# A change to a kernel

A Trainium2 kernel in Tile for eight cores. Each change is traced through the code before it is run; then its result is given, and at the end why.

## The inputs

From the reference program:

~~~python
D_MODEL = 1024
BATCH = 1
SEQ = 512
DEPTH = 1
CHUNK = 64
GMLP_GROUPS = 8
GMLP_GROUP_DIM = 64
GMLP_WIDTH = GMLP_GROUPS * GMLP_GROUP_DIM
GMLP_BLOCK = 128
DIFF_HEADS = 8
DIFF_QK_DIM = 64
DIFF_V_DIM = 2 * DIFF_QK_DIM
DIFF_QK_WIDTH = DIFF_HEADS * 2 * DIFF_QK_DIM
DIFF_WIDTH = DIFF_HEADS * DIFF_V_DIM
Q_BLOCK = 128
N_GROUPS = 4
EXPERTS_PER_GROUP = 8
N_EXPERTS = N_GROUPS * EXPERTS_PER_GROUP
EXPERT_TOPK = 2
EXPERT_HIDDEN = 512
DISPATCH_BLOCK = 256
ALPHA = (2.0 * DEPTH) ** 0.25
BETA = (8.0 * DEPTH) ** -0.25
LN_EPS = 1e-5
RMS_EPS = 1e-5
OFF_U = 0
OFF_V = OFF_U + GMLP_WIDTH
OFF_Q = OFF_V + GMLP_WIDTH
OFF_K = OFF_Q + DIFF_QK_WIDTH
OFF_VAL = OFF_K + DIFF_QK_WIDTH
OFF_GA = OFF_VAL + DIFF_WIDTH
OFF_GB = OFF_GA + D_MODEL
IN_WIDTH = OFF_GB + D_MODEL
kernel_name = 'hybrid_gmlp_diffattn_hmoe_deepnorm'
~~~

The reference program's inputs, by name, type and shape, before any split over the cores:

~~~text
x: bfloat16 [1, 512, 1024]
w_in: bfloat16 [1, 1024, 6144]
b_in: bfloat16 [1, 6144]
sg_ln_g: bfloat16 [1, 512]
sg_ln_b: bfloat16 [1, 512]
sg_w: bfloat16 [1, 8, 128, 128]
sg_b: bfloat16 [1, 8, 128]
w_branch_a: bfloat16 [1, 512, 1024]
lam_q1: bfloat16 [1, 64]
lam_k1: bfloat16 [1, 64]
lam_q2: bfloat16 [1, 64]
lam_k2: bfloat16 [1, 64]
subln_g: bfloat16 [1, 128]
w_branch_b: bfloat16 [1, 1024, 1024]
w_out: bfloat16 [1, 1024, 1024]
ln1_g: bfloat16 [1, 1024]
ln1_b: bfloat16 [1, 1024]
w_group: bfloat16 [1, 1024, 4]
b_group: bfloat16 [1, 4]
w_expert: bfloat16 [1, 1024, 32]
b_expert: bfloat16 [1, 32]
w_gate: bfloat16 [1, 32, 1024, 512]
w_up: bfloat16 [1, 32, 1024, 512]
w_down: bfloat16 [1, 32, 512, 1024]
ln2_g: bfloat16 [1, 1024]
ln2_b: bfloat16 [1, 1024]
~~~

## The kernel

This version passes the check below. Parts that the changes do not touch are left out, as marked.

~~~python
import math
from contextlib import ExitStack, nullcontext
import numpy as np
import concourse.bass as bass
import concourse.tile as tile
from concourse import mybir
from concourse.libnrt import (
    TRN2_NUM_CORES_PER_NODE,
    PhysicalAddress,
    get_dma_mask_from_physical,
    logical_to_physical_core_id,
)
BF = mybir.dt.bfloat16
F32 = mybir.dt.float32
AF = mybir.ActivationFunctionType
OP = mybir.AluOpType
AX = mybir.AxisListType
GROUPS = [list(range(8))]
ALPHA = 2.0 ** 0.25
ALL8 = ("core_a", "core_b", "hbm")
CAP = 64
ROWS = 32
PARTS = [(n, hf) for n in range(2) for hf in range(2)]
ARMS = 4 * TRN2_NUM_CORES_PER_NODE
def input_shard_spec():
    return {
        "sg_ln_g": (None, ALL8),
        "sg_ln_b": (None, ALL8),
# ... lines 29 to 36 left out
    }
def _split(v):
    import ml_dtypes
    hi = float(np.float32(v).astype(ml_dtypes.bfloat16))
    return hi, float(np.float32(v - hi).astype(ml_dtypes.bfloat16))
def _consts():
    p = np.arange(128)
    slopes = np.zeros((8, 128), np.float32)
    alibi = np.zeros((8, 2, 512), np.float32)
    kk = np.arange(512)
    for h in range(8):
        slope = 2.0 ** -(h + 1)
        slopes[h] = slope
        alibi[h, 0] = slope * 64 * (kk // 64)
        alibi[h, 1] = slope * (kk % 64)
    return slopes, alibi
def kernel(tc, ins, outs):
    nc = tc.nc
# ... lines 55 to 60 left out
    dep = mybir.DependencyInfo(mybir.DependencyClass.Sync, mybir.DependencyReason.DATA)
    with tc.sbuf_pool(name="sb", bufs=1) as sb, tc.sbuf_pool(name="wk", bufs=2) as wk, tc.psum_pool(
        name="ps", bufs=1
    ) as ps:
        def gbank(name):
            return ps.tile([128, 512], F32, name=name, tag="g", bufs=6)
        def tbank(name):
            return ps.tile([128, 1024], BF, name=name, tag="tp", bufs=2)
        ident = sb.tile([128, 128], BF, name="ident")
        xt = sb.tile([128, 4, 1024], BF, name="xt", tag="sA")
        x2 = x[0].rearrange("(i p) d -> p i d", p=128)
        for i in range(4):
            nc.sync.dma_start(out=xt[:, i, :], in_=x2[:, i, :])
        ones = sb.tile([128, 128], BF, name="ones")
# ... lines 75 to 80 left out
        actw = sb.tile([128, 2], F32, name="actw")
# ... lines 82 to 86 left out
        wgt = sb.tile([128, 8, 256], BF, name="wgt", tag="sD")
        wqk = sb.tile([128, 8, 2, 128], BF, name="wqk", tag="sE")
        wvv = sb.tile([128, 8, 192], BF, name="wvv", tag="sF")
        wu = sb.tile([128, 8, 64], BF, name="wu", tag="sG")
# ... lines 91 to 98 left out
        brow = sb.tile([1, 768], BF, name="brow")
# ... lines 100 to 107 left out
        rows = sb.tile([1, 704], BF, name="rows")
        roff = {}
        late = []
        off = 0
        for n, ap in (
            ("lam_q1", ins["lam_q1"][:, :]), ("lam_k1", ins["lam_k1"][:, :]),
# ... lines 114 to 117 left out
        ):
            w = ap.shape[1]
            if n in ("sg_b", "b_group", "b_expert"):
                late.append((rows[:, off : off + w], ap))
            else:
                nc.gpsimd.dma_start(out=rows[:, off : off + w], in_=ap)
            roff[n] = (off, off + w)
            off += w
        def row(a, b=None):
            return rows[:, roff[a][0] : roff[b or a][1]]
        qT = [sb.tile([66, 512], BF, name=f"qT{c}") for c in range(2)]
        kT = [sb.tile([66, 512], BF, name=f"kT{c}") for c in range(2)]
# ... lines 130 to 132 left out
        upper = sb.tile([128, 128], BF, name="upper")[:]
# ... lines 134 to 136 left out
        iota1 = sb.tile([128, 64], BF, name="iota1")[:]
# ... lines 138 to 140 left out
        same = sb.tile([128, 8, 16], BF, name="same")
# ... lines 142 to 150 left out
        above = sb.tile([128, 128], BF, name="above")
        nc.gpsimd.tensor_tensor(out=above[:], in0=samef, in1=upper, op=OP.mult)
        twos = sb.tile([64, 128], BF, name="twos")
        nc.gpsimd.memset(twos[:], float(CAP // ROWS))
        sel2 = sb.tile([2, 2, 64], BF, name="sel2")
# ... lines 156 to 160 left out
        fold = sb.tile([128, 112], BF, name="fold")
        nc.gpsimd.tensor_tensor(out=fold[:, 0:64], in0=ident[:, 0:64], in1=ident[:, 64:128], op=OP.add)
        nc.gpsimd.tensor_tensor(out=fold[:, 64:96], in0=fold[:, 0:32], in1=fold[:, 32:64], op=OP.add)
        nc.gpsimd.tensor_tensor(out=fold[:, 96:112], in0=fold[:, 64:80], in1=fold[:, 80:96], op=OP.add)
        selq = sb.tile([128, 4, 64], BF, name="selq")
        nc.gpsimd.memset(selq[:], 0.0)
        for q in range(4):
            nc.gpsimd.tensor_copy(out=selq[:, q, q * 16 : q * 16 + 16], in_=fold[:, 96:112])
        for out, in_ in late:
            nc.gpsimd.dma_start(out=out, in_=in_)
        sgw = sb.tile([128, 128], BF, name="sgw")
        nc.sync.dma_start(out=sgw[:], in_=ins["sg_w"][0, 0])
        slope = sb.tile([128, 1], F32, name="slope")
        nc.sync.dma_start(out=slope[:], in_=slope_d[bass.ds(pid, 1), :].rearrange("a p -> p a"))
        wa = sb.tile([128, 4, 128], BF, name="wa")
        wb = sb.tile([128, 2, 8, 512], BF, name="wb", tag="sH")
        wo = sb.tile([128, 2, 8, 512], BF, name="wo", tag="sI")
        sta = sb.tile([128, 8, 8], F32, name="sta")
        tgr = sb.tile([128, 8, 2, 64], BF, name="tgr")
        sgr = sb.tile([128, 4, 512], BF, name="sgr")
        yar = sb.tile([128, 8, 64], BF, name="yar")
        otr = sb.tile([128, 8, 64], BF, name="otr")
        stack = ExitStack()
        cc = stack.enter_context(
            tc.collective(replica_groups=GROUPS, shared_outs=[sta[:], tgr[:], sgr[:], otr[:], yar[:], wb[:], wo[:]], sems=7)
        )
        lnr = sb.tile([2, 4, 512], BF, name="lnr", tag="sL")
        wr = sb.tile([128, 8, 36], BF, name="wr")
        halfm = sb.tile([128, 128], F32, name="halfmt")
        DEPTH = 6
        queue = []
        def load(out, in_, size=1, depth=DEPTH):
            with tc.issue_after(queue[-1].ins) if queue else nullcontext():
                d = nc.sync.dma_start(out=out, in_=in_)
            if len(queue) >= depth:
                tc.add_manual_dep(d.ins, queue[-depth].ins.name, dep, reason="order")
            queue.extend([d] * size)
        LN = ("ln1_g", "ln1_b", "ln2_g", "ln2_b")
        load(out=wa[:], in_=ins["w_branch_a"][0].rearrange("(p k) c -> p k c", k=4))
        wgr = sb.tile([128, 2, 4, 4], BF, name="wgr")
        wer = sb.tile([128, 2, 4, 32], BF, name="wer")
# ... lines 202 to 206 left out
        def load_half(t, n, q, gate=None):
            half = ins[n][0].rearrange("(k p) c -> p k c", p=128)
            load(
                out=t[:, q, bass.ds(pid % 2 * 4, 4), :], in_=half[:, :, q * 512 : q * 512 + 512], size=4, depth=32
            )
            if gate is not None:
                tc.add_manual_dep(queue[-1].ins, gate.ins.name, dep, reason="order")
        load_half(wb, "w_branch_b", 0)
        wg_t = [sb.tile([128, 8, 512], BF, name=f"wg{e}") for e in range(4)]
        wu_t = [sb.tile([128, 8, 512], BF, name=f"wu{e}") for e in range(2)]
        wd_t = [sb.tile([128, 4, 1024], BF, name=f"wd{e}") for e in range(2)]
        def load_k(t, n, e, ks=range(8), depth=DEPTH):
            for k in ks:
                load(out=t[:, k, :], in_=ins[n][0, e, k * 128 : k * 128 + 128, :], depth=depth)
        PIECES = ((0, 512), (512, 256), (768, 256))
        def load_n(t, e, n):
            off, width = PIECES[n]
            c = slice(off, off + width)
            v = ins["w_down"][0, e].rearrange("(k p) c -> p k c", p=128)
            step = 512 // width
            for k in range(0, 4, step):
                load(out=t[:, k : k + step, c], in_=v[:, k : k + step, c])
        mhalf = sb.tile([128, 4], F32, name="mhalf")
        nc.vector.memset(mhalf[:], -0.5)
        epsr = sb.tile([1, 2, 2], F32, name="epsr")
# ... lines 232 to 235 left out
        def warm(n, data, gate=None):
            bank = gbank("warm")
            for j in range(n):
                mm = nc.tensor.matmul(bank[:, 0 : data.shape[1]], ones, data, start=True, stop=True)
                if j == 0 and gate is not None:
                    tc.add_manual_dep(mm.ins, gate.ins.name, dep, reason="order")
        warm(22, ones)
        xT = sb.tile([128, 8, 512], BF, name="xT", tag="sB")
# ... lines 244 to 250 left out
        val = sb.tile([128, 4, 128], BF, name="val")
        vg = sb.tile([128, 4, 64], F32, name="vg")
        def vals(i2):
            g = gbank(f"vv{i2}")
            for i in (2 * i2, 2 * i2 + 1):
                dst = g[:, (i % 2) * 192 : (i % 2) * 192 + 192]
                for k in range(8):
                    nc.tensor.matmul(
                        dst, xT[:, k, i * 128 : i * 128 + 128], wvv[:, k, :], start=k == 0, stop=False
                    )
                nc.tensor.matmul(dst, ones[0:1, :], brow[:, 512:704], start=False, stop=True)
            gv = g[:, 0:384].rearrange("p (i c) -> p i c", i=2)
            nc.scalar.activation(vg[:, 2 * i2 : 2 * i2 + 2, :], gv[:, :, 128:192], AF.Gelu)
            nc.vector.tensor_copy(out=val[:, 2 * i2 : 2 * i2 + 2, :], in_=gv[:, :, 0:128])
# ... lines 265 to 268 left out
        for j, off in enumerate((0, 128, 256, 384, 704)):
            w = min(128, 768 - off)
            nc.tensor.matmul(bcp[0:w, j : j + 1], brow[:, off : off + w], ones[0:1, 0:1], start=True, stop=True)
        bcol = sb.tile([128, 5], F32, name="bcol")
        nc.vector.tensor_copy(out=bcol[:, 0:4], in_=bcp[:, 0:4])
        nc.vector.tensor_copy(out=bcol[0:64, 4:5], in_=bcp[0:64, 4:5])
        bsc = sb.tile([128, 4], F32, name="bsc")
# ... lines 276 to 280 left out
        uT = sb.tile([64, 512], BF, name="uT")
# ... lines 282 to 285 left out
        lng = sb.tile([128, 2, 64], F32, name="lng")
        nc.scalar.copy(out=lng[:].rearrange("p a c -> p (a c)"), in_=mis[:, 128:256])
        st = sb.tile([128, 2, 4], F32, name="st")
        vsq = sb.tile([128, 4, 64], F32, name="vsq", tag="sM")
# ... lines 290 to 293 left out
        idl = sb.tile([128, 2, 128], BF, name="idl")
        xsel = sb.tile([128, 2, 192], BF, name="xsel")
        hsum = sb.tile([128, 64], F32, name="hsum")
        diffm = sb.tile([128, 128], F32, name="diffm")
# ... lines 298 to 313 left out
        dist = sb.tile([128, 128], F32, name="dist")
        diag = sb.tile([128, 128], BF, name="diag")
        ident_s = sb.tile([128, 128], BF, name="idents")
# ... lines 317 to 327 left out
        cc.wait_inc(cc.sems[0], inc, acquire=[sta[:]])
        lp = sb.tile([1, 2, 64], F32, name="lp")
# ... lines 330 to 332 left out
        le = sb.tile([1, 4], F32, name="le")
# ... lines 334 to 336 left out
        lr = sb.tile([1, 1], F32, name="lr")
        onef = sb.tile([1, 128], F32, name="onef")
        nc.vector.memset(onef[:], 1.0)
        sm = sb.tile([128, 8], F32, name="sm")
        nc.vector.tensor_reduce(out=sm[:], in_=sta[:].rearrange("p r f -> p f r"), axis=AX.X, op=OP.add)
        mu = sb.tile([128, 4], F32, name="mu")
        nc.vector.tensor_scalar(out=mu[:], in0=sm[:, 0:4], scalar1=1.0 / 512, scalar2=None, op0=OP.mult)
        mu2 = sb.tile([128, 4], F32, name="mu2")
        nc.vector.tensor_tensor(out=mu2[:], in0=mu[:], in1=mu[:], op=OP.mult)
        vr = sb.tile([128, 4], F32, name="vr")
# ... lines 347 to 349 left out
        rs = sb.tile([128, 4], F32, name="rs")
# ... lines 351 to 358 left out
        vn = sb.tile([128, 4, 64], F32, name="vn", tag="sN")
# ... lines 360 to 384 left out
        swT = sb.tile([128, 128], BF, name="swT")
# ... lines 386 to 392 left out
        nlam = sb.tile([128, 1], F32, name="nlam")
        with tc.issue_after(k_ins.ins):
            nc.vector.tensor_copy(out=nlam[:], in_=mis2[:, 0:1])
        subc = sb.tile([128, 1], F32, name="subc")
        nc.vector.tensor_scalar(out=subc[:], in0=mis[:, 0:1], scalar1=1.0 - lam_init, scalar2=None, op0=OP.mult)
        vn1 = sb.tile([128, 4, 64], F32, name="vn1")
# ... lines 399 to 401 left out
        vn2 = sb.tile([128, 4, 64], BF, name="vn2")
# ... lines 403 to 431 left out
        def scores(i):
            nk = (i + 1) * 128
            nm = sb.tile([128, 2], F32, name=f"nm{i}")
            l = sb.tile([128, 2], F32, name=f"l{i}")
# ... lines 436 to 448 left out
            for c in range(2):
                e = sb.tile([128, nk], BF, name=f"e{i}{c}")
# ... lines 451 to 453 left out
        def weights(i, es, l):
            nk = (i + 1) * 128
            r = sb.tile([128, 2], F32, name=f"r{i}")
            nc.vector.reciprocal(r[:], l[:])
            dg = wk.tile([128, 2, 128], BF, name="dg")
# ... lines 459 to 469 left out
            ats = wk.tile([128, 512], BF, name="ats")
# ... lines 471 to 475 left out
        oT = sb.tile([128, 512], BF, name="oT")
        r_ins = []
        def values(i, ats):
# ... lines 479 to 484 left out
            ms = sb.tile([128, 1], F32, name=f"ms{i}")
            osq = wk.tile([128, 128], F32, name="osq")
            nc.scalar.activation(osq[:], o[:, 0:128], AF.Square, scale=128.0 ** -0.5, accum_out=ms[:])
            rr = sb.tile([128, 1], F32, name=f"rr{i}")
# ... lines 489 to 491 left out
        def finish(i, o, rr, _):
            on = wk.tile([128, 128], BF, name="on")
            nc.vector.tensor_scalar(out=on[:], in0=o[:, 0:128], scalar1=rr[:], scalar2=None, op0=OP.mult)
            otp = tbank(f"otp{i}")
            t_ins = nc.tensor.transpose(otp[:, 0:128], on[:], ident)
            o_ins = nc.vector.tensor_scalar(
                out=oT[:, i * 128 : i * 128 + 128], in0=otp[:, 0:128], scalar1=subc[:], scalar2=None, op0=OP.mult
            )
            return t_ins, o_ins
        tg = sb.tile([128, 2, 512], BF, name="tg", tag="sK")
        def gates():
            for j in range(2):
                g = gbank(f"gt{j}")
                for k in range(8):
                    nc.tensor.matmul(
                        g[:], wgt[:, k, j * 128 : j * 128 + 128], xT[:, k, :], start=k == 0, stop=k == 7
                    )
                    if k == 7:
                        nc.scalar.activation(tg[:, j, :], g[:], AF.Tanh, bias=bsc[:, j : j + 1], scale=0.5)
                    yield
        gate_steps = gates()
        def gate(n):
            for _ in range(n):
                next(gate_steps, None)
# ... lines 516 to 524 left out
        for i in range(4):
            dst = gm[0:64, i * 128 : i * 128 + 128]
            nc.tensor.matmul(dst, vn2[:, i, :], swT[:], start=True, stop=False)
            nc.tensor.matmul(dst, ones[0:1, 0:64], row("sg_b"), start=False, stop=True)
        sgT = sb.tile([64, 512], BF, name="sgT")
        nc.vector.tensor_tensor(out=sgT[:], in0=uT[:], in1=gm[0:64, :], op=OP.mult)
# ... lines 531 to 533 left out
        cc.wait_inc(cc.sems[2], inc, acquire=[sgr[:]])
# ... lines 535 to 537 left out
        gate(2)
        def send_gates(j):
            return cc.remote_dma_broadcast_einops(
                tgr[:, :, j, :], tg[:, j, :], remote_sem=cc.sems[1], rearrange="R p (S f) -> S p R f"
            )
# ... lines 543 to 551 left out
        t_ins, _ = finish(2, *ov2)
        with tc.issue_after(t_ins.ins):
            ya = gbank("ya")
            for c in range(4):
                ya_mm = nc.tensor.matmul(ya[:], wa[:, c, :], sgr[:, c, :], start=c == 0, stop=c == 3)
        yas = sb.tile([128, 512], BF, name="yas")
        nc.scalar.copy(out=yas[:], in_=ya[:])
        with tc.issue_after(ya_mm.ins):
            finish(1, *ov1)
        last_o, o_ins = finish(0, *ov0)
# ... lines 562 to 564 left out
        cc.wait_inc(cc.sems[3], inc, acquire=[otr[:]])
# ... lines 566 to 568 left out
        cc.wait_inc(cc.sems[4], inc, acquire=[yar[:]])
        inc_g += send_gates(1)
        cc.wait_inc(cc.sems[1], inc_g, acquire=[tgr[:]])
        lnp = {}
        for j, n in enumerate(LN):
            g = gbank("lnb" + n)
            with tc.issue_after(last_o.ins):
                nc.tensor.matmul(g[:], sel2, lnr[:, j, :], start=True, stop=True)
            t = sb.tile([128, 512], BF, name=n + "_t")
            nc.scalar.copy(out=t[:], in_=g[:])
            lnp[n] = t
        stack.close()
        with tc.issue_after(r_ins[-1].ins):
            nc.gpsimd.tensor_copy(out=wr[:, :, 0:4], in_=wgr[:].rearrange("p h c e -> p (h c) e"))
            nc.gpsimd.tensor_copy(out=wr[:, :, 4:36], in_=wer[:].rearrange("p h c e -> p (h c) e"))
        mx = gbank("mx")
        for j in range(2):
            for hf in range(2):
                nc.tensor.matmul(
                    mx[:], xsel[:, j, 64 - hf * 64 : 192 - hf * 64],
                    xt[:, bass.ds(tpid // 2, 1), hf * 512 : hf * 512 + 512].rearrange("p a c -> p (a c)"),
                    start=j + hf == 0, stop=False, skip_group_check=True,
                )
        tgv = tgr[:].rearrange("p r j t -> p (r j t)")
        zT = sb.tile([128, 8, 64], BF, name="zT")
        z1 = sb.tile([128, 512], BF, name="z1", tag="sz0")[:]
        z2 = sb.tile([128, 512], BF, name="z2", tag="sz1")[:]
# ... lines 596 to 600 left out
        for hf in range(2):
            yb = gbank(f"yb{hf}")
            for m in range(4 * hf, 4 * hf + 4):
                for k in range(8):
# ... lines 605 to 607 left out
                    )
            sl = slice(hf * 256, hf * 256 + 256)
            with tc.issue_after(zt_ins.ins) if hf else nullcontext():
                nc.vector.scalar_tensor_tensor(
                    out=z2[:, sl], in0=tgv[:, 512 + hf * 256 : 768 + hf * 256], scalar=1.0, in1=yb[:, 0:256],
# ... lines 613 to 615 left out
        for k in range(8):
            for hf in range(2):
                nc.tensor.matmul(
                    mx[hf * 64 : hf * 64 + 64, :], zT[:, k, :], wo[:, hf, k, :],
                    start=False, stop=k == 7, skip_group_check=True,
                )
        def layer_bank(nm, n):
            pm = gbank(nm + "pm")
            nc.tensor.matmul(pm[:, 0:2], onef[:], epsr[:, n, :], start=True, stop=False, skip_group_check=True)
            return pm
        def layer_stats(bs, nm, pm, root=False):
            mv = sb.tile([128, 2], F32, name=nm + "mv")
            nc.vector.bn_aggr(out=mv[:], in_=bs[:])
            if root:
                nc.tensor.matmul(pm[:, 0:2], halfm[:], mv[:], start=False, stop=True, skip_group_check=True)
                pmean = gbank(nm + "pmean")
                nc.tensor.matmul(pmean[:, 0:1], halfm[:], mv[:, 0:1], start=True, stop=True, skip_group_check=True)
                va = sb.tile([128, 1], F32, name=nm + "va")
                rstd = sb.tile([128, 1], F32, name=nm + "rstd")
                nc.scalar.activation(va[:], pm[:, 0:1], AF.Square, bias=mv[:, 0:1], scale=-1.0)
                nc.scalar.activation(rstd[:], pm[:, 1:2], AF.Sqrt, bias=va[:])
                return pmean, rstd
            nc.tensor.matmul(pm[:, 0:2], halfm[:], mv[:], start=False, stop=True, skip_group_check=True)
            nc.tensor.matmul(pm[:, 2:3], diffm[:], mv[:, 0:1], start=True, stop=True, skip_group_check=True)
            mm = pm
            va = sb.tile([128, 1], F32, name=nm + "va")
            nc.vector.tensor_scalar(
                out=va[:], in0=pm[:, 2:3], scalar1=pm[:, 2:3], scalar2=pm[:, 1:2], op0=OP.mult, op1=OP.add
            )
            rstd = sb.tile([128, 1], F32, name=nm + "rstd")
            nc.gpsimd.tensor_tensor(out=rstd[:], in0=va[:], in1=mhalf[:, 0:1], op=OP.pow)
            return mm, rstd
        def layer_apply(s, gam, bet, out, mean, rstd, pieces, inner=False):
            t = sb.tile([128, 512], F32, name="lnt", tag="lnt")
            w = 512 // pieces
            cols = [slice(n * w, n * w + w) for n in range(pieces)]
            def centre(c):
                return nc.vector.scalar_tensor_tensor(
                    out=t[:, c], in0=s[c.start // 256][:, 0:256] if inner else s[:, c], scalar=mean[:, 0:1], in1=gam[:, c], op0=OP.subtract, op1=OP.mult
                )
            def scale(c):
                return nc.vector.scalar_tensor_tensor(
                    out=out[:, c], in0=t[:, c], scalar=rstd[:], in1=bet[:, c], op0=OP.mult, op1=OP.add
                )
            if inner:
                ahead = centre(cols[0])
                with tc.issue_after(ahead.ins):
                    nc.vector.reciprocal(rstd[:], rstd[:])
                done = scale(cols[0])
                with tc.issue_after(done.ins):
                    centre(cols[1])
                    scale(cols[1])
            else:
                for c in cols:
                    centre(c)
                for c in cols:
                    scale(c)
        hall = sb.tile([128, 4, 1024], BF, name="hall", tag="sA")
        Er = sb.tile([128, 4, 4], F32, name="Er")
        Fr = sb.tile([128, 4, 1], F32, name="Fr")
        rec = sb.tile([128, ROWS // 16, 1024], BF, name="rec")
        mostr = sb.tile([128, 8, 1], F32, name="mostr")
        cc = stack.enter_context(
            tc.collective(replica_groups=GROUPS, shared_outs=[hall[:], Er[:], Fr[:], rec[:], mostr[:]], sems=7)
        )
        hb = sb.tile([128, 512], BF, name="hb")
        pm1 = layer_bank("l1", 0)
        bs1 = sb.tile([128, 6], F32, name="bs1")
        nc.vector.bn_stats(out=bs1[:], in_=mx[:])
        mean, rstd = layer_stats(bs1, "l1", pm1)
        layer_apply(mx, lnp["ln1_g"], lnp["ln1_b"], hb, mean, rstd, 1)
        inc = 0
        for hf in range(2):
            inc += cc.remote_dma_broadcast_einops(
                hall[:, :, hf * 512 : hf * 512 + 512], hb[hf * 64 : hf * 64 + 64, :], remote_sem=cc.sems[0],
                repeat="R (q t) f -> S (R t) q f", sizes={"q": 4},
            )
        cc.wait_inc(cc.sems[0], inc, acquire=[hall[:]])
        htp = tbank("htp")
        for c in range(4):
            nc.tensor.transpose(
                htp[:, c * 128 : c * 128 + 128], hb[:].rearrange("p (j c) -> p c j", c=4)[:, c, :], ident
            )
        hT = sb.tile([128, 4, 128], BF, name="hT")
        nc.vector.tensor_copy(out=hT[:].rearrange("p c t -> p (c t)"), in_=htp[:, 0:512])
        lgp = gbank("lgp")
        for hf in range(2):
            for c in range(4):
                nc.tensor.matmul(
                    lgp[0:64, 0:36], hT[:, c, hf * 64 : hf * 64 + 64], wr[:, hf * 4 + c, :],
                    start=hf == 0 and c == 0, stop=False,
                )
        nc.tensor.matmul(lgp[0:64, 0:36], ones[0:1, 0:64], row("b_group", "b_expert"), start=False, stop=True)
        warm(6, hb[:])
        lg = lgp[0:64, 0:36]
        ngx = sb.tile([64, 1], F32, name="ngx")
        nc.vector.tensor_reduce(out=ngx[:], in_=lg[:, 0:4], axis=AX.X, op=OP.max, negate=True)
        ge = sb.tile([64, 4], F32, name="ge")
        gs = sb.tile([64, 1], F32, name="gs")
        pen = sb.tile([64, 4], F32, name="pen")
        pen_ins = nc.vector.tensor_scalar(out=pen[:], in0=lg[:, 0:4], scalar1=ngx[:], scalar2=0.0, op0=OP.add, op1=OP.is_lt)
        em = sb.tile([64, 32], F32, name="em")
# ... lines 718 to 722 left out
        tc.add_manual_dep(ge_ins.ins, em_ins.ins.name, dep, reason="order")
        nt = sb.tile([64, 1], F32, name="nt")
        nt_ins = nc.vector.tensor_reduce(out=nt[:], in_=em[:], axis=AX.X, op=OP.max, negate=True)
        ee = sb.tile([64, 32], F32, name="ee")
        ee_ins = nc.scalar.activation(ee[:], em[:], AF.Exp, bias=nt[:])
        with tc.issue_after(ee_ins.ins):
            nc.scalar.activation(actw[:, 1:2], ones[:, 0:1], AF.Silu)
        t8 = sb.tile([64, 8], F32, name="t8")
        nc.vector.max(out=t8[:], in_=em[:])
        ek = sb.tile([64, 32], F32, name="ek")
        esum = sb.tile([64, 1], F32, name="esum")
# ... lines 734 to 739 left out
        cc.wait_inc(cc.sems[1], inc, acquire=[Er[:]])
        rinv = sb.tile([64, 1], F32, name="rinv")
        with tc.issue_after(ek_ins.ins):
            nc.vector.tensor_tensor(out=rinv[:], in0=esum[:], in1=gs[:], op=OP.mult)
            w_ins = nc.vector.reciprocal(rinv[:], rinv[:])
# ... lines 745 to 747 left out
        cc.wait_inc(cc.sems[6], inc, acquire=[Fr[:]])
        goes = sb.tile([64, 8], BF, name="goes")
        with tc.issue_after(w_ins.ins):
            nc.vector.tensor_reduce(out=goes[:], in_=ek[:].rearrange("p (s e) -> p s e", e=4), axis=AX.X, op=OP.max)
            nc.vector.tensor_scalar(out=goes[:], in0=goes[:], scalar1=0.0, scalar2=None, op0=OP.is_gt)
# ... lines 753 to 755 left out
        tc.add_manual_dep(queue[first].ins, pen_ins.ins.name, dep, reason="order")
        warm(1, hb[:], ek_ins)
        mk = sb.tile([128, 4, 4], BF, name="mk")
        nc.vector.tensor_scalar(out=mk[:], in0=Er[:], scalar1=0.0, scalar2=None, op0=OP.is_gt)
        pf = gbank("pf")
        pfv = pf[:, 0:16].rearrange("p (q e) -> p q e", q=4)
        nc.tensor.matmul(pfv, upper, mk[:], start=True, stop=False)
        for q in range(3):
            nc.tensor.matmul(
                pfv[:, q + 1 :, :], ones, mk[:, q, :].unsqueeze(1).to_broadcast([128, 3 - q, 4]),
                start=False, stop=q == 2,
            )
        pos = sb.tile([128, 4, 4], BF, name="pos")
        nc.vector.scalar_tensor_tensor(out=pos[:], in0=pfv, scalar=1.0, in1=mk[:], op0=OP.add, op1=OP.mult)
        warm(2, hb[:])
        tot = gbank("tot")
        for q in range(4):
            nc.tensor.matmul(tot[:, 0:4], ones, mk[:, q, :], start=q == 0, stop=q == 3)
        nc.tensor.matmul(tot[:, 4:12], twos[:], goes[:], start=True, stop=True)
        most = sb.tile([128, 1], F32, name="most")
        nc.vector.tensor_reduce(out=most[:], in_=tot[:, 0:12], axis=AX.X, op=OP.max)
        inc = cc.remote_dma_broadcast_einops(mostr[:], most[:], remote_sem=cc.sems[5], repeat="R p f -> S p R f")
        cc.wait_inc(cc.sems[5], inc, acquire=[mostr[:]])
        P01 = sb.tile([128, 16, CAP], BF, name="P01", tag="sF")
        PW = sb.tile([128, 16, CAP], BF, name="PW", tag="sG")
        posf = pos[:].rearrange("p q e -> p (q e)")
        Wr = sb.tile([128, 4, 4], F32, name="Wr")
# ... lines 783 to 790 left out
        posx = sb.tile([128, 16], F32, name="posx")
        with tc.issue_after(p_ins.ins):
            nc.vector.scalar_tensor_tensor(
                out=posx[:].rearrange("p (q e) -> p q e", q=4), in0=pfv, scalar=1.0, in1=mk[:], op0=OP.add, op1=OP.mult
            )
        nc.gpsimd.tensor_tensor(out=Wr[:], in0=Er[:], in1=Fr[:].to_broadcast([128, 4, 4]), op=OP.mult)
        pw_ins = nc.gpsimd.tensor_tensor(
            out=PW[:], in0=P01[:], in1=Wf.unsqueeze(2).to_broadcast([128, 16, CAP]), op=OP.mult
        )
        xeT = sb.tile([128, 8, 256], BF, name="xeT", tag="sD")
# ... lines 801 to 814 left out
        NB = ROWS // 16
        come = sb.tile([128, 4], BF, name="come")
# ... lines 817 to 819 left out
        for q in range(3):
            nc.tensor.matmul(
                pu[:, q + 1 : 4], samef, come[:, q : q + 1].to_broadcast([128, 3 - q]), start=False, stop=q == 2
            )
        nc.tensor.matmul(pu[0:64, 8:16], upper[0:64, 0:64], goes[:], start=True, stop=True)
        pc = sb.tile([128, 4], BF, name="pc")
        nc.vector.scalar_tensor_tensor(out=pc[:], in0=pu[:, 0:4], scalar=1.0, in1=come[:], op0=OP.add, op1=OP.mult)
        pg = sb.tile([64, 8], BF, name="pg")
# ... lines 828 to 830 left out
        oh = sb.tile([128, 4, ROWS], BF, name="oh")
# ... lines 832 to 835 left out
        back = sb.tile([128, 4 * NB, 8, 16], BF, name="back", tag="sL")
        nc.gpsimd.tensor_tensor(
            out=back[:],
            in0=oh[:].rearrange("p q (c t) -> p (q c) t", t=16).unsqueeze(2).to_broadcast([128, 4 * NB, 8, 16]),
            in1=same[:].unsqueeze(1).to_broadcast([128, 4 * NB, 8, 16]), op=OP.mult,
        )
        og = sb.tile([64, NB, 8, 16], BF, name="og", tag="sN")
        nc.vector.tensor_tensor(
            out=og[:],
            in0=iota1[0:64, 0:ROWS].rearrange("p (c t) -> p c t", t=16).unsqueeze(2).to_broadcast([64, NB, 8, 16]),
            in1=pg[:].unsqueeze(1).unsqueeze(3).to_broadcast([64, NB, 8, 16]), op=OP.is_equal,
        )
        PT = sb.tile([128, 2, 4, 128], BF, name="PT", tag="sK")
        PB = sb.tile([128, 2, NB, 128], BF, name="PB", tag="sM")
        mine = sb.tile([128, NB, 64], BF, name="mine")
        wu23 = sb.tile([128, 2, 8, 512], BF, name="wu23", tag="sI")
        wd23 = sb.tile([128, 2, 4, 1024], BF, name="wd23", tag="sH")
# ... lines 853 to 860 left out
        ys = sb.tile([128, 2, 1024], BF, name="ys", tag="sE")
        hhs = []
        for pr in range(2):
            gp = gbank(f"gp{pr}")
            up = gbank(f"up{pr}")
            for a in range(2):
                e = 2 * pr + a
                for dstp, wt in ((gp, wg_t), (up, wu_t)):
                    for m in range(4):
                        off = (a * 4 + m) * 64
                        for k in range(8):
                            nc.tensor.matmul(
                                dstp[:, off : off + 64], wt[e][:, k, m * 128 : m * 128 + 128],
                                xeT[:, k, e * 64 : e * 64 + 64], start=k == 0, stop=k == 7,
                            )
            sl = wk.tile([128, 512], BF, name="sl")
            sl_ins = nc.scalar.activation(sl[:], gp[:], AF.Silu)
            hh = sb.tile([128, 2, 4, 64], BF, name=f"hh{pr}")
            nc.vector.tensor_tensor(out=hh[:].rearrange("p a m s -> p (a m s)"), in0=sl[:], in1=up[:], op=OP.mult)
            hhs.append(hh)
        with tc.issue_after(sl_ins.ins):
            nc.scalar.activation(actw[:, 0:1], ones[:, 0:1], AF.Sqrt)
        ptp = gbank("ptp")
        backv = back[:].rearrange("p (q c) r t -> p q (c r t)", q=4)
        for pr in range(2):
            for q in range(4):
                nc.tensor.matmul(
                    ptp[:, pr * NB * 128 : (pr + 1) * NB * 128], PWv[:, q, pr * 128 : pr * 128 + 128],
                    backv[:, q, :], start=q == 0, stop=q == 3,
                )
        nc.vector.tensor_copy(out=PB[:].rearrange("p a c t -> p (a c t)"), in_=ptp[:, 0 : 2 * NB * 128])
        ogp = tbank("ogp")
        for c in range(NB):
            nc.tensor.transpose(
                ogp[:, c * 64 : c * 64 + 64], og[:, c].rearrange("p r t -> p (r t)"), ident[0:64, 0:64]
            )
        nc.vector.tensor_copy(out=mine[:].rearrange("p c t -> p (c t)"), in_=ogp[:, 0 : NB * 64])
        mosta = sb.tile([128, 1], F32, name="mosta")
        nc.vector.tensor_reduce(out=mosta[0:1, :], in_=mostr[0:1], axis=AX.XY, op=OP.max)
        mosti = sb.tile([128, 1], mybir.dt.int32, name="mosti")
        nc.vector.tensor_copy(out=mosti[0:1, :], in_=mosta[0:1, :])
        part = sb.tile([128, 4, 1024], BF, name="part", tag="sB")
        def down(n, pr):
            off, width = PIECES[n]
            cs = slice(off, off + width)
            yp = gbank(f"yp{pr}{n}")
            for k in range(4):
                for a in range(2):
                    mm = nc.tensor.matmul(
                        yp[a * 64 : a * 64 + 64, 0:width], hhs[pr][:, a, k, :], wd_t[2 * pr + a][:, k, cs],
                        start=k == 0, stop=k == 3,
                    )
            if pr == 0:
                nc.vector.tensor_copy(out=ys[:, pr, cs], in_=yp[:, 0:width])
            else:
                nc.scalar.copy(out=ys[:, pr, cs], in_=yp[:, 0:width])
            return mm
        def combine(n):
            off, width = PIECES[n]
            cs = slice(off, off + width)
            for q in range(NB):
                cp = gbank(f"cp{n}{q}")
                for pr in range(2):
                    nc.tensor.matmul(cp[:, 0:width], PB[:, pr, q, :], ys[:, pr, cs], start=pr == 0, stop=pr == 1)
                if q % 2 == 0:
                    nc.vector.tensor_copy(out=part[:, q, cs], in_=cp[:, 0:width])
                else:
                    nc.scalar.copy(out=part[:, q, cs], in_=cp[:, 0:width])
            inc = cc.remote_dma_broadcast_einops(
                rec[:, 0:NB, cs], part[:, 0:NB, cs], remote_sem=cc.sems[2 + n], rearrange="R (S t) q f -> S (R t) q f"
            )
            if n == 0:
                tc.add_manual_dep(nc.cur_bb.bb.instructions[-1], queue[-4].ins.name, dep, reason="order")
            cc.wait_inc(cc.sems[2 + n], inc, acquire=[rec[:, 0:NB, cs]])
        down(0, 0)
        down(0, 1)
        combine(0)
        down(1, 0)
        down(1, 1)
        ahead = down(2, 0)
        with tc.issue_after(ahead.ins):
            combine(1)
            down(2, 1)
            combine(2)
        stack.close()
        fin = sb.tile([128, 2, 8, 256], BF, name="fin")
        with tc.issue_after(pw_ins.ins):
            nc.gpsimd.memset(fin[:], 0.0)
        ob = sb.tile([128, 512], BF, name="ob")
        ov = outs[0][0].rearrange("(r t) d -> t r d", t=64)
        def tail(cc, tag, pick, rows, blocks):
            acc = [gbank(tag + f"acc{n}") for n in range(2)]
            pm2 = layer_bank(tag + "l2", 1)
            bs2 = sb.tile([128, 2, 6], F32, name=tag + "bs2")
            for n in range(2):
                for j in range(2):
                    nc.tensor.matmul(
                        acc[n][:, 0:256], idl[:, j, :], hb[:, n * 256 : n * 256 + 256],
                        start=j == 0, stop=False, skip_group_check=True,
                    )
            for off in (0, 256, 512, 768):
                hs = slice(off // 512 * 64, off // 512 * 64 + 64)
                for q in range(blocks):
                    nc.tensor.matmul(
                        acc[off // 256 % 2][hs, 0:256], pick[:, q, :], rows[:, q, off : off + 256],
                        start=False, stop=q == blocks - 1, skip_group_check=True,
                    )
            for n in range(2):
                nc.vector.bn_stats(out=bs2[:, n, :], in_=acc[n][:, 0:256])
            mean, rstd = layer_stats(bs2, tag + "l2", pm2, True)
            layer_apply(acc, lnp["ln2_g"], lnp["ln2_b"], ob, mean, rstd, 2, True)
            for arm in tc.SwitchCoreId([mybir.EngineType.Pool, mybir.EngineType.SP, mybir.EngineType.Activation], n=ARMS):
                rank = arm.logical % 8
                phys = [
                    logical_to_physical_core_id(arm.logical - rank + r, arm.node_id_4 & 1, trn_type="TRN2")
                    for r in range(8)
                ]
                to = PhysicalAddress.from_phys(phys[0])
                for n, hf in PARTS if rank else ():
                    pr = slice(hf * 64, hf * 64 + 64)
                    cc.remote_dma(
                        fin[pr, n, rank, :], ob[pr, n * 256 : n * 256 + 256], remote_sem=cc.sems[2 * n + hf],
                        pid=to.pnc, routing_id=to.rid,
                        dma_engine_mask=get_dma_mask_from_physical(phys[rank], phys[0]),
                    )
                if rank == 0:
                    cc.wait_entry_barrier(synchronizes=[fin[:]])
                    total = sum(bin(get_dma_mask_from_physical(p, phys[0])).count("1") for p in phys[1:])
                    for n, hf in PARTS:
                        cc.wait_inc(cc.sems[2 * n + hf], total, acquire=[fin[hf * 64 : hf * 64 + 64, n]])
                    own = ov[:, 0, :].rearrange("t (h n c) -> n h t c", h=2, n=2)
                    nc.sync.dma_start(out=own[0], in_=ob[:, 0:256])
                    nc.gpsimd.dma_start(out=own[1], in_=ob[:, 256:512])
                    for n, hf in PARTS:
                        off = hf * 512 + n * 256
                        eng = nc.sync if hf == 0 else nc.scalar
                        eng.dma_start(out=ov[:, 1:8, off : off + 256], in_=fin[hf * 64 : hf * 64 + 64, n, 1:8])
        count = nc.values_load(mosti[0:1, 0:1], min_val=0, max_val=512)
        with tc.If(count <= CAP, preferred_fallthrough_block=True) as fits:
            with tc.collective(replica_groups=GROUPS, shared_outs=[fin[:]], sems=4) as cc:
                tail(cc, "f", mine, rec, NB)
        with fits.Else():
            nc.vector.memset(part[:], 0.0)
            nc.vector.tensor_scalar(out=posx[:], in0=posx[:], scalar1=float(CAP), scalar2=None, op0=OP.add)
            with tc.For_i(0, 512 // CAP, 1):
                nc.vector.tensor_scalar(out=posx[:], in0=posx[:], scalar1=float(CAP), scalar2=None, op0=OP.subtract)
                nc.vector.tensor_tensor(
                    out=P01[:], in0=iota1.unsqueeze(1).to_broadcast([128, 16, CAP]),
                    in1=posx[:].unsqueeze(2).to_broadcast([128, 16, CAP]), op=OP.is_equal,
                )
                nc.vector.tensor_tensor(
                    out=PW[:], in0=P01[:], in1=Wf.unsqueeze(2).to_broadcast([128, 16, CAP]), op=OP.mult
                )
                for k in range(8):
                    d = gbank(f"od{k}")
                    for q in range(4):
                        nc.tensor.matmul(
                            d[:, 0:256], hall[:, q, k * 128 : k * 128 + 128], P01v[:, q, :], start=q == 0, stop=q == 3
                        )
                    nc.vector.tensor_copy(out=xeT[:, k, :], in_=d[:, 0:256])
                otp = tbank("optp")
                for pr in range(2):
                    for q in range(4):
                        nc.tensor.transpose(
                            otp[:, (pr * 4 + q) * 128 : (pr * 4 + q) * 128 + 128],
                            PWv[:, q, pr * 128 : pr * 128 + 128], ident,
                        )
                nc.vector.tensor_copy(out=PT[:].rearrange("p a q t -> p (a q t)"), in_=otp[:])
                for pr in range(2):
                    gp, up = gbank(f"ogp{pr}"), gbank(f"oup{pr}")
                    for a in range(2):
                        e = 2 * pr + a
                        for dstp, wt in ((gp, wg_t), (up, wu_t)):
                            for k in range(8):
                                nc.tensor.matmul(
                                    dstp[a * 64 : a * 64 + 64, :], xeT[:, k, e * 64 : e * 64 + 64], wt[e][:, k, :],
                                    start=k == 0, stop=k == 7,
                                )
                    sl = wk.tile([128, 512], BF, name="sl")
                    nc.scalar.activation(sl[:], gp[:], AF.Silu)
                    nc.vector.tensor_tensor(out=sl[:], in0=sl[:], in1=up[:], op=OP.mult)
                    htp2 = tbank(f"ohtp{pr}")
                    for m in range(4):
                        nc.tensor.transpose(htp2[:, m * 128 : m * 128 + 128], sl[:, m * 128 : m * 128 + 128], ident)
                    nc.vector.tensor_copy(
                        out=hhs[pr][:].rearrange("p a m s -> p m a s"),
                        in_=htp2[:, 0:512].rearrange("p (m a s) -> p m a s", m=4, a=2),
                    )
                for n in range(2):
                    cs = slice(n * 512, n * 512 + 512)
                    for pr in range(2):
                        yp = gbank(f"oy{pr}{n}")
                        for k in range(4):
                            for a in range(2):
                                nc.tensor.matmul(
                                    yp[a * 64 : a * 64 + 64, :], hhs[pr][:, a, k, :], wd_t[2 * pr + a][:, k, cs],
                                    start=k == 0, stop=k == 3,
                                )
                        nc.vector.tensor_copy(out=ys[:, pr, cs], in_=yp[:])
                    for q in range(4):
                        cp = gbank(f"oc{n}{q}")
                        for pr in range(2):
                            nc.tensor.matmul(cp[:], PT[:, pr, q, :], ys[:, pr, cs], start=pr == 0, stop=pr == 1)
                        nc.vector.tensor_tensor(out=part[:, q, cs], in0=part[:, q, cs], in1=cp[:], op=OP.add)
            rec2 = fin[:].rearrange("p a b c -> p (a b c)").rearrange("p (q c) -> p q c", q=4)
            with tc.collective(replica_groups=GROUPS, shared_outs=[rec2], sems=1) as c2:
                inc = c2.remote_dma_broadcast_einops(
                    rec2, part[:], remote_sem=c2.sems[0], rearrange="R (S t) q f -> S (R t) q f"
                )
                c2.wait_inc(c2.sems[0], inc, acquire=[rec2])
            nc.vector.tensor_copy(out=part[:], in_=rec2)
            with tc.collective(replica_groups=GROUPS, shared_outs=[fin[:]], sems=4) as cc:
                tail(cc, "o", selq, part, 4)
~~~

## The check

Each version is built for the chip and then run in the instruction-level simulator with its race detector on. The run must end, and the outputs must be finite and agree with the reference within bounds. A version can fail by a data race, a semaphore race, a deadlock, NaN or inf, wrong values, a read of memory that it has not written, or a refusal by the build. The simulator fills memory that was never written with NaN and refuses most reads of bytes that still belong to an earlier tile. Tile gives a tile its slot at its first write; tiles of one tag take their slots in the order in which the code first writes them, while other ready work may be reordered; a deadlock over slots is found when the kernel is built. The race detector takes semaphore waits and drains, with what follows from them, as order. Queue order serves between TensorE's matmuls and transposes, except in the row-tile case below; on another engine it does not order a compute instruction's write after an earlier compute instruction's read, whatever the distance. It also counts as data races, when nothing orders them, two engines on one PSUM bank and 32-partition quadrant, reads included; two matmuls from different row tiles of one tiling mode into one bank and quadrant; and two Pool instructions in which different Q7 cores both read or both write the same 16 partitions, the cores being counted from each operand's start partition. A wait on an engine's compute instruction covers its earlier compute instructions. Most reads of SBUF or PSUM bytes last written under another tensor's name are refused, padding included.

## Change 1, to the kernel above

~~~diff
--- before.py
+++ after.py
@@ -932,23 +932,7 @@
             if n == 0:
                 tc.add_manual_dep(nc.cur_bb.bb.instructions[-1], queue[-4].ins.name, dep, reason="order")
             cc.wait_inc(cc.sems[2 + n], inc, acquire=[rec[:, 0:NB, cs]])
-        down(0, 0)
-        down(0, 1)
-        combine(0)
-        down(1, 0)
-        down(1, 1)
-        ahead = down(2, 0)
-        with tc.issue_after(ahead.ins):
-            combine(1)
-            down(2, 1)
-            combine(2)
-        stack.close()
-        fin = sb.tile([128, 2, 8, 256], BF, name="fin")
-        with tc.issue_after(pw_ins.ins):
-            nc.gpsimd.memset(fin[:], 0.0)
-        ob = sb.tile([128, 512], BF, name="ob")
-        ov = outs[0][0].rearrange("(r t) d -> t r d", t=64)
-        def tail(cc, tag, pick, rows, blocks):
+        def residual(tag):
             acc = [gbank(tag + f"acc{n}") for n in range(2)]
             pm2 = layer_bank(tag + "l2", 1)
             bs2 = sb.tile([128, 2, 6], F32, name=tag + "bs2")
@@ -958,15 +942,40 @@
                         acc[n][:, 0:256], idl[:, j, :], hb[:, n * 256 : n * 256 + 256],
                         start=j == 0, stop=False, skip_group_check=True,
                     )
-            for off in (0, 256, 512, 768):
+            return acc, pm2, bs2
+        def fold(state, pick, rows, blocks, offs):
+            acc, _, bs2 = state
+            for off in offs:
                 hs = slice(off // 512 * 64, off // 512 * 64 + 64)
                 for q in range(blocks):
                     nc.tensor.matmul(
                         acc[off // 256 % 2][hs, 0:256], pick[:, q, :], rows[:, q, off : off + 256],
                         start=False, stop=q == blocks - 1, skip_group_check=True,
                     )
-            for n in range(2):
-                nc.vector.bn_stats(out=bs2[:, n, :], in_=acc[n][:, 0:256])
+                if off == 512:
+                    nc.vector.bn_stats(out=bs2[:, 0, :], in_=acc[0][:, 0:256])
+        down(0, 0)
+        down(0, 1)
+        combine(0)
+        down(1, 0)
+        down(1, 1)
+        ahead = down(2, 0)
+        with tc.issue_after(ahead.ins):
+            combine(1)
+            last = down(2, 1)
+            with tc.issue_after(last.ins):
+                state = residual("f")
+                combine(2)
+                fold(state, mine, rec, NB, (0, 256, 512))
+        stack.close()
+        fin = sb.tile([128, 2, 8, 256], BF, name="fin")
+        with tc.issue_after(pw_ins.ins):
+            nc.gpsimd.memset(fin[:], 0.0)
+        ob = sb.tile([128, 512], BF, name="ob")
+        ov = outs[0][0].rearrange("(r t) d -> t r d", t=64)
+        def tail(cc, tag, state):
+            acc, pm2, bs2 = state
+            nc.vector.bn_stats(out=bs2[:, 1, :], in_=acc[1][:, 0:256])
             mean, rstd = layer_stats(bs2, tag + "l2", pm2, True)
             layer_apply(acc, lnp["ln2_g"], lnp["ln2_b"], ob, mean, rstd, 2, True)
             for arm in tc.SwitchCoreId([mybir.EngineType.Pool, mybir.EngineType.SP, mybir.EngineType.Activation], n=ARMS):
@@ -998,7 +1007,8 @@
         count = nc.values_load(mosti[0:1, 0:1], min_val=0, max_val=512)
         with tc.If(count <= CAP, preferred_fallthrough_block=True) as fits:
             with tc.collective(replica_groups=GROUPS, shared_outs=[fin[:]], sems=4) as cc:
-                tail(cc, "f", mine, rec, NB)
+                fold(state, mine, rec, NB, (768,))
+                tail(cc, "f", state)
         with fits.Else():
             nc.vector.memset(part[:], 0.0)
             nc.vector.tensor_scalar(out=posx[:], in0=posx[:], scalar1=float(CAP), scalar2=None, op0=OP.add)
@@ -1070,4 +1080,6 @@
                 c2.wait_inc(c2.sems[0], inc, acquire=[rec2])
             nc.vector.tensor_copy(out=part[:], in_=rec2)
             with tc.collective(replica_groups=GROUPS, shared_outs=[fin[:]], sems=4) as cc:
-                tail(cc, "o", selq, part, 4)
+                again = residual("o")
+                fold(again, selq, part, 4, (0, 256, 512, 768))
+                tail(cc, "o", again)
~~~

### Trace

1. The hunks, in order.
 - Hunk 1 moves the down/combine calls, `fin`, `ob` and `ov` lower, and turns the head of `tail` into `residual(tag)`. That makes three `gbank` tiles (tag "g", bufs=6): acc0, acc1 and the `layer_bank` tile. It also makes the SBUF tile `bs2` and issues the identity matmuls.
 - Hunk 2 adds `fold(state, pick, rows, blocks, offs)`, with `bn_stats` of acc[0] at `off == 512`. `residual("f")` and `fold(..., (0, 256, 512))` now run before `stack.close()`. `tail` now starts at `bn_stats` of acc[1].
 - Hunk 3, the If arm: `fold(state, mine, rec, NB, (768,))`, then `tail(cc, "f", state)`.
 - Hunk 4, the Else arm: `residual("o")`, a fold over all four offsets, then `tail`.

2. Names. Does `def fold` damage the tile `fold = sb.tile([128, 112], ...)`? The printed uses of the tile are its own three adds and the `selq` copies, `in_=fold[:, 96:112]`. All execute before the rebinding. The nested functions partly left out (`scores`, `weights`, `values`) are called before it too. The new name holds a function only from the definition on, and its later uses are all calls. `last = down(2, 1)` gets a matmul from `return mm`. No printed line is hurt.

3. Arithmetic of the fold, run by hand for "f" with blocks = NB = 32 // 16 = 2.
 - off 0: hs = 0:64, acc[0], columns 0:256 of rec, q = 0, 1.
 - off 256: hs = 0:64, acc[1].
 - off 512: 512 // 512 * 64 = 64, so hs = 64:128, and 512 // 256 % 2 = 0 gives acc[0]. After it both halves of acc[0] are full, and `bn_stats` into bs2[:, 0, :] reads a finished bank.
 - off 768: hs = 64:128, 768 // 256 % 2 = 1, acc[1]. `tail` then fills bs2[:, 1, :], and `bn_aggr` in `layer_stats` sees both halves.

 For "o" blocks = 4 with q = 0..3, same banks and same order. The sums equal the old ones.

4. Accumulation bits. `residual` issues j = 0 with start=True over 128 output partitions, then j = 1 with start=False. The Trainium skill on PSUM says that such a first matmul clears the whole 2 KiB bank over the quadrants written, and that later ones add where the bit is set. Every fold matmul has start=False, on columns 0:256 whose bits j = 0 set. Does anything else with start=True enter these banks between the part outside the If and the part inside it? `combine(2)` writes cp20 and cp21, which are separate tiles of tag "g". Two live tiles never share a slot, and each fills one bank ([128, 512] F32 is 2048 bytes per partition). The partial sums survive.

5. The bank fl2pm: `nc.tensor.matmul(pm[:, 0:2], onef[:], epsr[:, n, :], start=True, stop=False, ...)` now stands outside the If; the `halfm` matmul with start=False stands inside. The contraction is 1 row and then 128 rows, as the two code lines say; these are not two row tiles of one tiling mode, and a control-flow edge now lies between them. The fold matmuls contract over 128 partitions and differ only in output partitions 0:64 and 64:128, so they differ in column tile, not row tile.

6. Reads of rec. Offsets 0 and 256 read columns 0:512, acquired by `cc.wait_inc(cc.sems[2 + n], inc, acquire=[rec[:, 0:NB, cs]])` with n = 0 (sems[2]). Offset 512 reads 512:768, which is PIECES[1], acquired on sems[3]. Offset 768 reads 768:1024, PIECES[2], on sems[4]. All three waits precede their readers in code. Is reading before `stack.close()` legal? The tensor is handed over by the acquire, and sta is used the same way: `tensor_reduce` of `sta` follows its wait inside the first collective. No semaphore, increment or wait is changed or removed, so no new wait is open to other increments.

7. Could the early fold stall a core that others need? The PE queue could hold fold instructions waiting for sems[2] or sems[3] data. Those sends depend on combine(0) and combine(1) of every core, which lie ahead of `residual` in PE order because of `issue_after(last.ins)`. Even if fold(512) were placed ahead of the cp2 matmuls, it would wait only on pieces 0 and 1, and no core's piece 0 or 1 depends on another core's piece 2. There is no cycle between cores.

8. Slots of tag "g" before the If. After down(2,1) the live ones are yp12 (until `nc.scalar.copy`), facc0, facc1 and fl2pm, then cp20 and cp21: six at the worst moment, fewer once yp12 is copied. yp12's copy feeds ys and needs no later bank; the cp copies feed part. Every holder other than the three f tiles drains by itself.

9. Slots inside the arms. The If arm: three held plus flpmean ("fl2pmean") makes four. The Else arm needs the pessimistic count: suppose the f tiles stay held throughout, leaving three.
 - The loop body holds gp and up together (two), then one od, oy or oc at a time, each drained by a copy or add. Three suffice.
 - `residual("o")` takes all three: oacc0, oacc1, ol2pm. Then ol2pmean wants a fourth. ol2pm's last readers are the two ScalarE activations, `pm[:, 0:1]` and `pm[:, 1:2]`. They need mv, va and the finished pm, but not pmean. The code places them after the pmean matmul on another engine, so they can proceed and release ol2pm, after which pmean gets the slot.

 So even that reading ends. If the f tiles are instead released by their last use in the If arm, there is more room.

10. PSUM engine conflicts. VectorE's `bn_stats` on acc[0] may overlap PE's offset 768 matmuls, but those go to acc[1], another bank. In "o" the same holds. The If arm's DVE read of acc[1] follows PE writes to that tile, and Tile tracks it as read after write. `layer_apply` reads both acc tiles after their writers. ScalarE reads only fl2pm, after the PE write to it, while the pmean matmul writes a different bank.

11. Operands. `bn_stats` takes one PSUM input and writes SBUF fp32. `mine` and `rec` are bf16 SBUF operands; `mine` is written by `tensor_copy` from ogp before down(0, 0). `hb`, `idl`, `onef` and `epsr` come earlier. bs2 merely starts life sooner, at 48 bytes per partition. Else still overwrites `part` with `memset` as before, and the added PE reads touch rec and mine, neither of which Else writes.

12. Weighing. No step found a fault. The riskiest new access is the PSUM state facc0, facc1 and fl2pm carried across the If, with the Else arm's four banks behind it; the ScalarE activations that read only `pm` close the slot question. How the builder records a release of an outer tile in one arm is not printed, and that remains the doubt. The forecast is that the version passes; were it to fail, a slot deadlock at build would be the likeliest form.

Verdict before the run: it passes the check (chance of passing: 77 in 100).

### Result

The version deadlocked.

~~~text
concourse.bass_interp.DeadlockException: Deadlock detected!
Tile od0_7072 (needed by I-7057, BassTileLoopBlock from kernel.py::1015) is waiting for a slot of tag 'g' of pool 'ps' (bufs=6); only 3 of that tag's slots are held (by facc0_4494, facc1_4495, fl2pm_4496), but this control-flow block can't start until as many are free as its body uses.
If the tiles on a line above must be live at the same time, raise bufs= for their tag or give some of them another tag.
Core 0, ins I-7290, InstRemoteDMABroadcastHostgenTriggerAnt from kernel.py::1077 deadlocked waiting for instruction I-7275, InstTensorTensor from kernel.py::1074 to complete in instruction I-7290
Core 0, ins I-7290, InstRemoteDMABroadcastHostgenTriggerAnt from kernel.py::1077 deadlocked waiting for instruction I-7283, InstTensorTensor from kernel.py::1074 to complete in instruction I-7290
Core 0, ins I-7291, InstRemoteWaitInc from kernel.py::1080 deadlocked waiting for 
~~~

## Trying a fix

The first line says that `od0` of the Else arm's loop cannot get a slot of "g": three of six are held by `facc0`, `facc1` and `fl2pm`, and a control-flow block starts only when as many are free as its body uses. Three are free, so the body uses more. Its printed tiles are eight `od`, two `gp`, two `up`, four `oy` and eight `oc`. The trace counted three as enough by assuming each drains in turn. The later lines, the last of them cut, wait on work behind that loop. The change allocates the three tiles before the If, while `fold(state, mine, rec, NB, (768,))` and `tail(cc, "f", state)` use them inside it. A repair must end their use before the If. Finishing `ob` there keeps the early folds and needs no bank more.

~~~diff
--- before.py
+++ after.py
@@ -974,9 +974,10 @@
         ob = sb.tile([128, 512], BF, name="ob")
         ov = outs[0][0].rearrange("(r t) d -> t r d", t=64)
-        def tail(cc, tag, state):
+        def settle(tag, state):
             acc, pm2, bs2 = state
             nc.vector.bn_stats(out=bs2[:, 1, :], in_=acc[1][:, 0:256])
             mean, rstd = layer_stats(bs2, tag + "l2", pm2, True)
             layer_apply(acc, lnp["ln2_g"], lnp["ln2_b"], ob, mean, rstd, 2, True)
+        def tail(cc):
             for arm in tc.SwitchCoreId([mybir.EngineType.Pool, mybir.EngineType.SP, mybir.EngineType.Activation], n=ARMS):
                 rank = arm.logical % 8
@@ -1005,9 +1006,10 @@
                         eng = nc.sync if hf == 0 else nc.scalar
                         eng.dma_start(out=ov[:, 1:8, off : off + 256], in_=fin[hf * 64 : hf * 64 + 64, n, 1:8])
+        fold(state, mine, rec, NB, (768,))
+        settle("f", state)
         count = nc.values_load(mosti[0:1, 0:1], min_val=0, max_val=512)
         with tc.If(count <= CAP, preferred_fallthrough_block=True) as fits:
             with tc.collective(replica_groups=GROUPS, shared_outs=[fin[:]], sems=4) as cc:
-                fold(state, mine, rec, NB, (768,))
-                tail(cc, "f", state)
+                tail(cc)
         with fits.Else():
             nc.vector.memset(part[:], 0.0)
@@ -1083,3 +1085,4 @@
                 again = residual("o")
                 fold(again, selq, part, 4, (0, 256, 512, 768))
-                tail(cc, "o", again)
+                settle("o", again)
+                tail(cc)
~~~

The last readers of `facc0`, `facc1`, `fl2pm` and `fl2pmean` now stand before the If, so all six slots can be free for the loop. Of what the f tiles' work produces, only `ob`, in SBUF, crosses the branch. Before the If the f tiles need four slots, and the `cp` tiles drain by their copies. The Else arm computes `ob` anew before sending it. The new risk is the order of an outer `ob` write against sends inside the nested arms, which Tile should track as for other outer tiles. Chance of passing: 85 in 100.

The patched version passed the check.

The run confirms that no slot deadlock is left and that `ob` may cross the branch in the arm that the inputs take, and which arm that is is not printed; the patched version was not run on a chip. The patch cures the fault and keeps the early folds, but offset 768 leaves the If arm and the Else path computes `ob` twice. "wait on work behind that loop": the adds at 1074 stand inside it. "must end their use before the If": a body asking for three slots or fewer would also fit.

## Why change 1 failed

The deciding rule is in the message itself: a control-flow block starts only when as many slots are free "as its body uses". The exact number is not printed; it is likely all six. In the kernel before change 1 no printed "g" tile was live across the If, so six could be free.

The build stops while the instructions are being ordered, so no program exists and nothing reaches a chip.

The trace in hindsight. Step 9 went wrong: "The loop body holds gp and up together (two), then one od, oy or oc at a time ... Three suffice." It took the least number that a strictly serial body could live with, and assumed that slots are asked for tile by tile. Nothing ties the `od` tiles to one at a time: eight of them precede `ogp`, each with its own sums. Counting the body's `gbank` calls against 6 − 3 would have raised the question.

The same step's alternative, release "by their last use in the If arm", does not occur: the message shows all three held at the loop. Its account of `residual("o")` beside three held tiles was never tested, since in the patched version the f tiles end before the If.

Step 12 put the doubt in the right place, tiles carried across the If and a slot deadlock at build, yet let the close of the slot question in step 9 stand. Step 7 gives too strong a reason: `issue_after(last.ins)` puts `residual` behind `last` and does not itself order the `combine` matmuls ahead of it. The failure did not turn on that.

Recounted, step 8's six and step 11's 48 bytes hold.

To carry over. When a change makes pool tiles live across a control-flow block, such as a `For_i` in an arm of an If, subtract them from `bufs=` and compare what is left with what the block's body takes of that tag as a whole, not with the least a serial body could manage with.
